# Rebalancing of the late top-k rounds and rescheduling of the first paired-product session's opening steps across SP, PE, Pool, ACT and DVE

A Trainium2 kernel in raw Bass, reviewed for correctness before it was run.

## The reference

~~~python
import jax, jax.numpy as jnp
from jax import lax
import numpy as np
D_MODEL = 1024
BATCH = 1
SEQ = 1024
DEPTH = 2
N_HEADS_A = 8
HEAD_DIM = 64
WIDTH_A = N_HEADS_A * HEAD_DIM
N_IDX_HEADS = 8
IDX_DIM = 32
TOPK_MAX = 256
Q_BLOCK = 128
IDX_SCALE = (N_IDX_HEADS ** -0.5) * (IDX_DIM ** -0.5)
N_GROUPS_B = 8
GROUP_DIM_B = 64
WIDTH_B = N_GROUPS_B * GROUP_DIM_B
CHUNK = 128
IN_SPLITS = (WIDTH_A, HEAD_DIM, HEAD_DIM, N_IDX_HEADS * IDX_DIM, IDX_DIM, N_IDX_HEADS, WIDTH_B, WIDTH_B)
IN_WIDTH = WIDTH_A + 2 * HEAD_DIM + N_IDX_HEADS * IDX_DIM + IDX_DIM + N_IDX_HEADS + 2 * WIDTH_B
CONV_WIDTH = 31
D_FF = 4 * D_MODEL
ROPE_THETA = 10000.0
EPS = 1e-6
N_EVEN = (DEPTH + 1) // 2
N_ODD = DEPTH // 2
kernel_name = "hybrid_dsa_gmlp_conformer_block"
def rms_norm(x, g):
    xf = x.astype(jnp.float32)
    y = xf * lax.rsqrt(jnp.mean(xf * xf, axis=-1, keepdims=True) + EPS)
    return (y * g.astype(jnp.float32)).astype(x.dtype)
def rope(x, positions):
    d = x.shape[-1]
    half = d // 2
    inv_freq = ROPE_THETA ** (-jnp.arange(half, dtype=jnp.float32) * 2.0 / d)
    ang = positions.astype(jnp.float32)[..., None] * inv_freq
    cos = jnp.cos(ang)[:, :, None, :]
    sin = jnp.sin(ang)[:, :, None, :]
    xf = x.astype(jnp.float32)
    x1, x2 = xf[..., :half], xf[..., half:]
    out = jnp.concatenate([x1 * cos - x2 * sin, x2 * cos + x1 * sin], axis=-1)
    return out.astype(x.dtype)
def split_columns(z, sizes):
    outs, start = [], 0
    for s in sizes:
        outs.append(z[..., start:start + s])
        start += s
    return outs
def dsa_attention(q, k, v, qi, ki, wi):
    B, S = q.shape[0], q.shape[1]
    topk = min(TOPK_MAX, S // 4)
    nb = S // Q_BLOCK
    key_pos = jnp.arange(S)
    ki32 = ki.astype(jnp.float32)
    def to_blocks(a):
        return a.reshape((B, nb, Q_BLOCK) + a.shape[2:]).swapaxes(0, 1)
    def block_fn(args):
        blk, qb, qib, wib = args
        t = blk * Q_BLOCK + jnp.arange(Q_BLOCK)
        causal = key_pos[None, :] <= t[:, None]
        logits = jnp.einsum('bqhe,bse->bqhs', qib.astype(jnp.float32), ki32)
        score = jnp.einsum('bqh,bqhs->bqs', wib.astype(jnp.float32), jax.nn.relu(logits))
        score = jnp.where(causal[None], score, -jnp.inf)
        _, idx = lax.top_k(score, topk)
        k_sel = jax.vmap(lambda kk, ii: kk[ii])(k, idx)
        v_sel = jax.vmap(lambda vv, ii: vv[ii])(v, idx)
        valid = idx <= t[None, :, None]
        att = jnp.einsum('bqhd,bqkd->bqhk', qb.astype(jnp.float32),
                         k_sel.astype(jnp.float32)) * (HEAD_DIM ** -0.5)
        att = jnp.where(valid[:, :, None, :], att, -jnp.inf)
        p = jax.nn.softmax(att, axis=-1)
        out = jnp.einsum('bqhk,bqkd->bqhd', p, v_sel.astype(jnp.float32))
        return out.astype(qb.dtype)
    out = lax.map(block_fn, (jnp.arange(nb), to_blocks(q), to_blocks(qi), to_blocks(wi)))
    return out.swapaxes(0, 1).reshape(B, S, -1)
def spatial_gating(uv, g_v, w_s, b_s):
    B, S = uv.shape[0], uv.shape[1]
    u, vv = uv[..., :WIDTH_B], uv[..., WIDTH_B:]
    vv = rms_norm(vv, g_v)
    vv = vv.reshape(B, S // CHUNK, CHUNK, N_GROUPS_B, GROUP_DIM_B)
    w = w_s * jnp.tril(jnp.ones((CHUNK, CHUNK), dtype=w_s.dtype))[None]
    sv = jnp.einsum('gij,bcjgd->bcigd', w, vv) + b_s.T[None, None, :, :, None]
    return u * sv.reshape(B, S, WIDTH_B)
def even_layer(x, positions, g_norm, w_in, g_q, g_k, g_kidx, g_vb, w_s, b_s, w_out):
    B, S, _ = x.shape
    h = rms_norm(x, g_norm)
    z = h @ w_in
    q, k, v, qi, ki, wi, u, vb = split_columns(z, IN_SPLITS)
    q = rope(rms_norm(q.reshape(B, S, N_HEADS_A, HEAD_DIM), g_q), positions)
    k = rope(rms_norm(k, g_k)[:, :, None, :], positions)[:, :, 0]
    qi = rope(qi.reshape(B, S, N_IDX_HEADS, IDX_DIM), positions)
    ki = rope(rms_norm(ki, g_kidx)[:, :, None, :], positions)[:, :, 0]
    wi = wi * IDX_SCALE
    a_out = dsa_attention(q, k, v, qi, ki, wi)
    b_out = spatial_gating(jax.nn.gelu(jnp.concatenate([u, vb], axis=-1)), g_vb, w_s, b_s)
    return x + jnp.concatenate([a_out, b_out], axis=-1) @ w_out
def odd_layer(x, g_norm, w_pw1, w_dw, b_dw, g_conv, w_pw2):
    h = rms_norm(x, g_norm)
    z = h @ w_pw1
    y = z[..., :D_MODEL] * jax.nn.sigmoid(z[..., D_MODEL:])
    y = lax.conv_general_dilated(
        y, w_dw[:, None, :].astype(y.dtype), window_strides=(1,),
        padding=[(CONV_WIDTH - 1, 0)], dimension_numbers=('NWC', 'WIO', 'NWC'),
        feature_group_count=D_MODEL) + b_dw
    y = jax.nn.silu(rms_norm(y, g_conv))
    return x + y @ w_pw2
def channel_mixer(x, g_norm, w1, w2):
    h = rms_norm(x, g_norm)
    return x + jnp.square(jax.nn.relu(h @ w1)) @ w2
def setup_inputs(seed: int = 0) -> dict:
    key = jax.random.key(seed)
    ks = jax.random.split(key, 24)
    f32 = jnp.float32
    nrm = lambda k, shape, scale: jax.random.normal(k, shape, f32) * scale
    gain = lambda k, shape: 1.0 + 0.05 * jax.random.normal(k, shape, f32)
    x = jax.random.normal(ks[0], (BATCH, SEQ, D_MODEL), f32)
    offs = jax.random.randint(ks[1], (BATCH, 1), 0, 1024, dtype=jnp.int32)
    positions = (offs + jnp.arange(SEQ, dtype=jnp.int32)[None, :]).astype(jnp.int32)
    return {
        "x": x,
        "positions": positions,
        "ev_g_norm": gain(ks[2], (N_EVEN, D_MODEL)),
        "ev_w_in": nrm(ks[3], (N_EVEN, D_MODEL, IN_WIDTH), D_MODEL ** -0.5),
        "ev_g_q": gain(ks[4], (N_EVEN, HEAD_DIM)),
        "ev_g_k": gain(ks[5], (N_EVEN, HEAD_DIM)),
        "ev_g_kidx": gain(ks[6], (N_EVEN, IDX_DIM)),
        "ev_g_vb": gain(ks[7], (N_EVEN, WIDTH_B)),
        "ev_w_s": nrm(ks[8], (N_EVEN, N_GROUPS_B, CHUNK, CHUNK), 0.5 * CHUNK ** -0.5),
        "ev_b_s": 1.0 + nrm(ks[9], (N_EVEN, N_GROUPS_B, CHUNK), 0.05),
        "ev_w_out": nrm(ks[10], (N_EVEN, WIDTH_A + WIDTH_B, D_MODEL), (WIDTH_A + WIDTH_B) ** -0.5),
        "od_g_norm": gain(ks[11], (N_ODD, D_MODEL)),
        "od_w_pw1": nrm(ks[12], (N_ODD, D_MODEL, 2 * D_MODEL), D_MODEL ** -0.5),
        "od_w_dw": nrm(ks[13], (N_ODD, CONV_WIDTH, D_MODEL), CONV_WIDTH ** -0.5),
        "od_b_dw": nrm(ks[14], (N_ODD, D_MODEL), 0.01),
        "od_g_conv": gain(ks[15], (N_ODD, D_MODEL)),
        "od_w_pw2": nrm(ks[16], (N_ODD, D_MODEL, D_MODEL), D_MODEL ** -0.5),
        "ff_g_norm": gain(ks[17], (DEPTH, D_MODEL)),
        "ff_w1": nrm(ks[18], (DEPTH, D_MODEL, D_FF), D_MODEL ** -0.5),
        "ff_w2": nrm(ks[19], (DEPTH, D_FF, D_MODEL), 0.5 * D_FF ** -0.5),
    }
def reference(x, positions, ev_g_norm, ev_w_in, ev_g_q, ev_g_k, ev_g_kidx, ev_g_vb,
              ev_w_s, ev_b_s, ev_w_out, od_g_norm, od_w_pw1, od_w_dw, od_b_dw,
              od_g_conv, od_w_pw2, ff_g_norm, ff_w1, ff_w2):
    for layer in range(DEPTH):
        i = layer // 2
        if layer % 2 == 0:
            x = even_layer(x, positions, ev_g_norm[i], ev_w_in[i], ev_g_q[i], ev_g_k[i],
                           ev_g_kidx[i], ev_g_vb[i], ev_w_s[i], ev_b_s[i], ev_w_out[i])
        else:
            x = odd_layer(x, od_g_norm[i], od_w_pw1[i], od_w_dw[i], od_b_dw[i],
                          od_g_conv[i], od_w_pw2[i])
        x = channel_mixer(x, ff_g_norm[layer], ff_w1[layer], ff_w2[layer])
    return x
_drawn_inputs = setup_inputs
def setup_inputs(seed=0):
    import zlib
    import numpy as np
    out = dict(_drawn_inputs(seed))
    spreads = {}
    factors = {'ev_g_q': 8.0,
     'ev_g_k': 8.0,
     'ev_g_kidx': 5.064,
     'ev_g_vb': 7.143,
     'od_b_dw': 6.855,
     'ev_b_s': 4.107,
     'od_g_norm': 3.249,
     'od_g_conv': 3.043}
    for name, (base, spread) in spreads.items():
        noise = np.random.default_rng([zlib.crc32(name.encode()), seed]).standard_normal(out[name].shape)
        drawn = base * np.exp(spread * noise) if base else spread * noise
        out[name] = __import__('jax').numpy.asarray(drawn.astype(out[name].dtype))
    for name, factor in factors.items():
        out[name] = (out[name] * factor).astype(out[name].dtype)
    return out
~~~

## The kernel before

This version passed the check below.

Parts that the change does not touch are left out, as marked.

~~~python
from contextlib import ExitStack
import numpy as np
import concourse.bass as bass
from concourse import mybir
ALU = mybir.AluOpType
ACT = mybir.ActivationFunctionType
F32 = mybir.dt.float32
F32R = mybir.dt.float32r
I32 = mybir.dt.int32
AX_X = mybir.AxisListType.X
P = 128
SEQ = 1024
D = 1024
KT = D // P
HALF = 512
HT = HALF // P
HEADS, HD = 8, 64
IH, ID = 8, 32
TOPK = 256
ROUNDS = TOPK // 8
GROUPS, GD = 8, 64
IDX_SCALE = (IH ** -0.5) * (ID ** -0.5)
CONV = 31
EPS = 1e-6
K0, QI0, WI0, V0 = 0, 96, 352, 360
KH = HD // 2 + ID // 2
C0 = 424
CHUNK_COLS = [C0, 512, 512, 512]
KV, QC, UC, VC = range(4)
ORDER = ((KV, QC, UC, VC), (KV, UC, VC, QC))
NSTEP = 32
NEG = -1e30
TAKEN = -3e38
G_EV, G_FF0, G_OD, G_CONV, G_FF1, B_DW = range(6)
ZB = 16
WOUT, FF0, PW1, PW2, FF1 = ZB, ZB + 8, ZB + 72, ZB + 88, ZB + 96
EARLY = (2, 3, 6, 7)
SOLO0, SOLO = 3, 1
PRE = 3
NBLOCK = ZB + 160
STAGES = [("wout", 0, WOUT, 8), ("ff0", 0, FF0, 16 * SOLO0), ("wout", 1, WOUT, 8), ("pw1", 0, PW1, 16),
# ... lines 42 to 44 left out
FIRST = {}
# ... lines 46 to 49 left out
NUNIT = _n
AHEAD = 3
NORM_AT, Q_AT = (3, 2), 6
CAT_AT = ((2, 5), (1, 4))
LAST_CAT_AT = 7
# ... lines 55 to 60 left out
IN_FLIGHT = (4, 2)
KEYS_TURN = {(5, 3): 0, (6, 1): 1, (6, 7): 2, (7, 6): 3, (19, 1): 4, (20, 1): 5, (21, 1): 6, (22, 1): 7}
QI_TURN = {(7, 2): 2, (8, 6): 3, (20, 7): 4, (24, 0): 5}
LOGIT_PLAN = {8: 4, 9: 4, 10: 4, 11: 4, **{at: 3 for at in range(21, 31)}, 31: 2}
LATE = 6
QI_LATE = {25: 6, 27: 7}
TOPK_PLAN = {11: 1, 12: 1, 13: 1, 14: 1, 15: 1, 18: 1, 23: 1, 24: 1}
TOPK_BESIDE = (12, 13, 14, 15, 20, 21, 22, 23)
LEFT_OUT = P // 8
assert sum(TOPK_PLAN.values()) + len(TOPK_BESIDE) == LEFT_OUT
TOPK_ALONE = (25, 25, 26, 26, 27, 27, 29)
TOPK_HEADS = (13, 16, 21)
SPLIT_BEHIND = (16, 19, 23)
STEPS_01 = 2 * (LEFT_OUT + ROUNDS)
ROUNDS_67 = 19
LATE_GROUPS = [(4, 5)] * ROUNDS + [(6, 7)] * ROUNDS_67 + [(6,)] * (ROUNDS - ROUNDS_67)
LATE_SLOTS = {**{a: 1 for a in range(34, 55) if a not in (42, 50)}, **{a: 2 for a in (36, 37, 43, 45, 51, 53, 54)}}
assert sum(LATE_SLOTS.values()) == 2 * (ROUNDS - ROUNDS_67)
def late_groups_at(u, end):
    cost = [sum(t + 1.5 for t in tiles) for tiles in LATE_GROUPS]
    at = [sum(cost[:n + 1]) * end / sum(cost) for n in range(len(cost))]
    return [tiles for tiles, when in zip(LATE_GROUPS, at) if u < when <= u + 1]
LATE_STEPS = [(t, take) for tiles in LATE_GROUPS for take in range(2) for t in tiles]
LATE_STEPS += [(7, take) for _ in range(ROUNDS - ROUNDS_67) for take in range(2)]
def late_step_before(n):
    return max((at for at in range(n) if LATE_STEPS[at][0] % 2 == LATE_STEPS[n][0] % 2), default=None)
def late_steps_through(t):
    return STEPS_01 + 1 + max(at for at, (tile, _) in enumerate(LATE_STEPS) if tile == t)
X_SQUARES = {9: (0, 1), 10: (2, 3, 4), 11: (5, 6, 7)}
SPATIAL_AT = {(14, -1): 0, (15, -1): 1, (16, -1): 2, (19, -1): 3, (26, 0): 4, (27, 2): 5, (28, 2): 6, (29, -1): 7}
Q_FIRST = (29, -1)
SLOTS_AT = {(29, 2): 0, (29, 5): 1, (30, 0): 2, (30, 3): 3, (30, 6): 4, (31, 0): 5, (31, 3): 6, (31, 6): 7}
QI_ROTATE = {4: 2, 6: 3, 19: 4, 20: 5, 27: 6, 28: 7}
Q_ROTATE = {8: 0, 11: 1, 29: 2, 31: 3}
LOGIT_TILES = [(t, h, c0, min(c0 + HALF, P * (t + 1))) for t in range(2, 8) for h in range(IH)
# ... lines 96 to 102 left out
def turned_at(half, a):
    if a in (32, 33, 34) and half:
        return 32 if a == 32 else None
    b = a - 2 if half else a - 1 if a <= HEADS else a - 3
    first = 32 * half if half or a <= HEADS else HEADS
    return b if first <= b < 32 * half + 32 else None
def summed_at(half, a):
    if a in (34, 35) and half:
        return 32 if a == 34 else None
    b = a - 3 if half else a - 2 if a <= HEADS + 1 else a - 4
    first = 32 * half if half or a <= HEADS + 1 else HEADS
    return b if first <= b < 32 * half + 32 else None
def slots_of(half):
# ... lines 116 to 127 left out
TOPK_BEFORE = {sum(IH * ((t + 4) // 4) for t in range(2, 6)) - back: n for back, n in {6: 2, 5: 1, 3: 1, 2: 1, 1: 1}.items()}
# ... lines 129 to 152 left out
TR = transposition_groups()
CATS = [n for key, n in TR.items() if key[0] == "cat"]
LOGITS = [0, 0, 0]
# ... lines 156 to 158 left out
UPS = {("ff0", 0): 0, ("ff0", 1): 8 * SOLO0, ("ff1", 0): FF0_HIDDEN, ("ff1", 1): FF0_HIDDEN + 8 * SOLO}
HIDDEN = FF0_HIDDEN + 16 * SOLO
def chunks_of(stage):
    return range(SOLO if stage == "ff1" else SOLO0)
PAIRS = [(FF0, q) for q in range(SOLO0, 4)] + [(FF1, q) for q in range(SOLO, 4)]
EARLY_PAIRS = 4 - SOLO0
TERMS = 7
A11, A12, S1, S2, S3, A22, S4 = range(TERMS)
PAIRED_STAGES = 2 * len(PAIRS)
PRODUCTS = [(n, term) for n in range(PAIRED_STAGES) for term in range(TERMS)
            if n % 2 or n < 2 * EARLY_PAIRS or term not in (A11, A12)]
START = [4 * min(v for v, (at, _) in enumerate(PRODUCTS) if at == n) for n in range(PAIRED_STAGES)]
SESSION = [0, START[2 * EARLY_PAIRS], 4 * len(PRODUCTS)]
UNITS_BEFORE = [FIRST["pw1", 0], NUNIT]
READS = {A11: ((0, 0),), A12: ((0, 1),), S1: ((1, 0), (1, 1)), S2: ((0, 0),), S3: ((0, 0), (1, 0)), A22: ((1, 1),),
         S4: ((0, 1),)}
W_SUMS = (S1, S2, S3, S4)
B_SUMS = (S1, S2, S3, A22)
STARTS = (A11, A12, S1)
COPIED = (S1, S2, A22)
W_AHEAD = 6
# ... lines 180 to 190 left out
W_LOADS = [(m, pair_block(stage_of(2 * m)) + 2 * m % 4 + 4 * lower, late)
           for m in range(SESSION[2] // 2) for lower, late in READS[term_of(2 * m)]]
W_SLOTS = 4
SESSION_LOADS = [sum(2 * m < first for m, _, _ in W_LOADS) for first in SESSION]
# ... lines 195 to 205 left out
SQUARE_AT = {(A12, 0): 0, (A12, 1): 2, (S3, 0): 12, (S3, 1): 14, (A22, 0): 16, (A22, 1): 18, (S4, 0): 19, (S4, 1): 21}
SQUARES = [(n, term, z) for n in range(0, PAIRED_STAGES, 2) for term, z in sorted(SQUARE_AT, key=SQUARE_AT.get)
# ... lines 208 to 214 left out
EARLY_INPUT_AT = (9, 8, 7, 6, 4, 3, 2, 1)
CONV_IN = {("ff0", 1): "conv0", ("ff1", 0): "conv1"}
CONSTS = 3
CONSTS_IN = 16 * 4
CREDIT = 2
CONV_BANK = 4
ON_POOL = {2: CONV}
CONV_ORDER = ([(k, ct) for group in ((0, 1, 2), (3, 4, 5), (6, 7)) for k in range(CONV) for ct in group],
              [(k, ct) for group in ((0, 1), (3, 4), (5, 6, 7)) for k in range(CONV) for ct in group
               if k >= ON_POOL.get(ct, 0)])
BANK_OF_TILE = ((0, 1, 2, 0, 1, 2, 0, 1), (0, 1, 0, 2, 0, 1, 2, 0))
POOL_TAPS = [(k, ct) for ct in ON_POOL for k in range(1, ON_POOL[ct])]
# ... lines 227 to 236 left out
PRE_TAPS = [3, 3, 3, 2, 2, 2, 1, 1]
# ... lines 238 to 242 left out
PRE_FROM = FF1_FROM + sum(FF1_TAPS)
# ... lines 244 to 247 left out
SQUARED = (range(8), (0, 1, 3, 4, 2, 5, 6, 7))
SQUARED_AT = ([0, 0, 1, 1, 1, 1, 2, 2], [2] * 4)
PRE_SWISH = {(1, 1, 2): 0, (1, 1, 3): 1, (2, 0, 0): 2, (2, 0, 1): 3, (2, 0, 2): 4, (2, 0, 3): 5, (2, 1, 0): 6, (2, 1, 1): 7}
# ... lines 251 to 261 left out
def build(nc, x_t, positions, inv_freq, weights, gains, g_head, g_vb, w_s, b_s, w_dw, out_t):
    with ExitStack() as ctx:
# ... lines 264 to 267 left out
        KB = 1024
# ... lines 269 to 379 left out
        x_kept = nc.dram_tensor("x_kept", (P, KT, HALF), F32)
        x_early = [nc.dram_tensor(f"x_early{half}", (P, KT, HALF), F32) for half in range(2)]
        m1_kept = nc.dram_tensor("m1_kept", (P, 4 * PRE, HALF), F32)
        c11_kept = nc.dram_tensor("c11_kept", (P, 4 * PRE, HALF), F32)
# ... lines 384 to 389 left out
        psum = nc.alloc_psum_tensor("psum", [P, 8, HALF], F32)
# ... lines 391 to 406 left out
        def sem(name):
            return ctx.enter_context(nc.semaphore(name))
# ... lines 409 to 508 left out
        PREPS = ["z0", "z1", "ff0_0", "pw1_0", "ff0_1", "pw1_1", "ff1_0", "ff1_1"]
        PREP = {name: n for n, name in enumerate(PREPS)}
        SUMS = ["z0", "z1", "ff0_0", "ff0_1", "pw1_0", "pw1_1", "ff1_0", "ff1_1"]
        SUM = {name: n for n, name in enumerate(SUMS)}
        STATS = ["z0", "z1", "ff0_0", "ff0_1", "pw1_0", "conv0", "pw1_1", "ff1_0", "conv1", "ff1_1"]
        STAT = {name: n for n, name in enumerate(STATS)}
        MEANS = [s for s in STATS if s[0] != "z"]
        MEAN = {name: n for n, name in enumerate(MEANS)}
        OPERAND = {("ff0", 0): (h_buf, hid_buf), ("pw1", 0): (h_buf, None), ("ff0", 1): (hid_buf, h_buf),
# ... lines 518 to 586 left out
        def b_split(v, part, j):
            return b_first[:, part, j, :] if v == 0 else hid_buf[:, part, 4 * (v % 2) + j, :]
        def b_halves(v, z, part):
            return b_first[:, part, 2 * z:2 * z + 2, :] if v == 0 else hid_buf[:, part, b_tiles(v, z), :]
        def b_block(n, row, col):
            whole = pair_hid[:, col] if n % 2 else (h_first, h_second)[col][:]
            return lambda z: whole[:, 4 * row + 2 * z:4 * row + 2 * z + 2, :]
        def b_source(v, z):
            n, term = PRODUCTS[v]
            if term in (A11, A12):
# ... lines 597 to 604 left out
        def _(sp):
# ... lines 606 to 647 left out
            def c11_load(i):
# ... lines 649 to 651 left out
                else:
                    sp.wait_ge(b_lo, 2 * PRODUCTS.index((n - 1, A11)) + 2)
                    sp.wait_ge(b_sum, b_sums_through(PRODUCTS.index((n - 1, S1))))
                sp.dma_start(pair_hid[:, 0, 0:4, :], c11_kept[:, 4 * i:4 * i + 4, :]).then_inc(c11_back, 16)
# ... lines 656 to 666 left out
            def pair_loads(session):
                for n in range(SESSION_LOADS[session], SESSION_LOADS[session + 1]):
                    m, block_index, late = W_LOADS[n]
                    at, nth = n % W_SLOTS, n - SESSION_LOADS[session]
                    stage, term = PRODUCTS[m // 2]
                    if n == loads_of(m)[0] and m % 2 == 0:
# ... lines 673 to 676 left out
                        if session and stage % 2 and term == A11 and stage // 2 + 1 < len(PAIRS):
                            m1_load(stage // 2 + 1 - EARLY_PAIRS)
                    if nth < 2:
                        sp.wait_ge(lo_up, 32 + UNITS_BEFORE[session])
                    elif nth < W_SLOTS and session:
                        sp.wait_ge(hid_lo, CREDIT + HIDDEN)
                    elif nth < W_SLOTS:
                        sp.wait_ge(qk_masked, 64)
                    else:
                        user = W_LOADS[n - W_SLOTS][0]
                        if term_of(2 * user) in W_SUMS:
                            sp.wait_ge(w_summed, w_sums_through(user))
                        else:
                            sp.wait_ge(w_lo, user + 1)
                    src = weights[block_index:block_index + 2, :, 4 * late:4 * late + 4, :].rearrange("a p k n -> p a k n")
                    sp.dma_start(w_tile[at], src).then_inc(w_tile_in[at], 16)
                    if session == 0 and nth == W_SLOTS - 1:
                        keep_second_input()
                if session == 0:
                    for n in range(SESSION_LOADS[1] - W_SLOTS, SESSION_LOADS[1] - 2):
                        user = W_LOADS[n][0]
                        if term_of(2 * user) in W_SUMS:
                            sp.wait_ge(w_summed, w_sums_through(user))
                        else:
                            sp.wait_ge(w_lo, user + 1)
            for name, half, first_block, count in STAGES:
                first = FIRST[name, half]
                if name == "pre":
                    for j in range(count):
# ... lines 706 to 763 left out
        def _(pe):
# ... lines 765 to 944 left out
            def attention(half):
                first, end = FIRST["wout", half], 32 * half + 32
                for a in slots_of(half)[0 if half else HEADS:]:
                    attention_slot(a, half)
                    if a == end + 1:
                        pe.wait_ge(cat_lo, 8 * half + 7)
                        pe.wait_ge(qk_masked, end)
                        gated_half(first, 0)
                gated_half(first + 1, 1)
# ... lines 954 to 1026 left out
                                nc.tensor.matmul(psum[:, r, :], hi, operand[:, 0, k, :], start=k == 0, stop=False,
                                                 skip_group_check=True)
                                nc.tensor.matmul(psum[:, r, :], hi, operand[:, 1, k, :], start=False, stop=False,
                                                 skip_group_check=True)
                                mm = nc.tensor.matmul(psum[:, r, :], lo, operand[:, 0, k, :], start=False,
                                                      stop=k % 4 == 3, skip_group_check=True)
                            mm.then_inc(unit_up if kh else m1_up, 1)
                            if (i, kh, r) == (1, 1, 0):
                                mean_of("conv1", sum_lo)
            def pair_products(session):
                for g in range(SESSION[session], SESSION[session + 1]):
                    v, term, p = g // 4, term_of(g), g % 4
                    if g == 2:
                        mean_of("ff0_1", sum_lo)
                    pe.wait_ge(w_lo, g // 2 + 1)
                    before = before_in_bank(g)
                    if session and stage_of(g) % 2 == 0 and term == S2:
                        pe.wait_ge(m1_seeded, 4 * (stage_of(g) // 2 - EARLY_PAIRS) + p + 1)
                    elif before is not None:
                        pe.wait_ge(product_copied if copied(before) else product_read, reads_through(before, copied(before)))
                    elif session == 0 and term == A11:
                        pe.wait_ge(unit_read, UNITS_BEFORE[0] - 3 + p)
                    elif session == 0 and p == 3:
                        pe.wait_ge(h_second_up, KT + 1)
                    cols = slice(p * P, (p + 1) * P)
                    for j in range(4):
                        if p == 0 and j % 2 == 0:
                            pe.wait_ge(b_lo, 2 * v + j // 2 + 1)
                        row = w_rows(g).start + j
                        acc, hi, lo = product_bank(g), w_buf[:, 0, row, cols], w_buf[:, 1, row, cols]
# ... lines 1057 to 1091 left out
        def _(pool):
# ... lines 1093 to 1105 left out
            def split_lo(w, src, dst_hi, dst_lo, done=lo_up):
                pool.wait_ge(hi_up, w + 1)
                nc.gpsimd.tensor_tensor(dst_lo, src, dst_hi.bitcast(F32), ALU.subtract).then_inc(done, 1)
            chain = [3]
            def link(ins):
# ... lines 1111 to 1116 left out
            T = nc.gpsimd.tensor_tensor
# ... lines 1118 to 1129 left out
            def index_queries(s, t):
# ... lines 1131 to 1138 left out
                link(nc.gpsimd.tensor_copy(qi_stack[:, :, 0, :], q))
                T(qi_stack[:, :, 1, :], q, qi_stack[:, :, 0, :].bitcast(F32), ALU.subtract).then_inc(qi_done, 1)
            def queries(s, t):
                pool.wait_ge(z_read, s + 1)
# ... lines 1143 to 1201 left out
            def split_queries(t):
                pool.wait_ge(q_split, t)
                pool.wait_ge(tr_up, TR["q", t - 1, 1] + 1)
                stack, q = stack_of(t), q_tok[:, t]
                link(nc.gpsimd.tensor_scalar(q, q, -(HD ** -0.5), None, ALU.mult))
                link(nc.gpsimd.tensor_copy(stack[:, :, 0, :], q))
                T(stack[:, :, 1, :], q, stack[:, :, 0, :].bitcast(F32), ALU.subtract).then_inc(q_split, 1)
            def mask(t):
                pool.wait_ge(topk_step, late_steps_through(t))
                nc.gpsimd.tensor_scalar(score[t][:], score[t][:], 0.9 * TAKEN, -NEG, ALU.is_gt, ALU.mult
                                        ).then_inc(late_mask, 1)
            def first_low_weights(m):
                pool.wait_ge(w_hi, m + 1)
                T(w_pair(m, 1), w_source(m), w_pair(m, 0).bitcast(F32), ALU.subtract).then_inc(w_lo, 1)
            def first_low_activations(v, z):
                pool.wait_ge(b_hi, 2 * v + z + 1)
                pool.wait_ge(b_lo, 2 * v + z)
                T(b_halves(v, z, 1), b_source(v, z), b_halves(v, z, 0).bitcast(F32), ALU.subtract).then_inc(b_lo, 1)
            def add_taps(first, count):
                for n in range(first, first + count):
                    k, ct = POOL_TAPS[n]
                    pool.wait_ge(conv_scaled, n + 1)
                    if k == 1:
                        pool.wait_ge(conv_first, 1 + list(ON_POOL).index(ct))
                    if n:
                        pool.wait_ge(conv_pool, n)
                    T(c_buf[:, ct, :], c_buf[:, ct, :], scaled_tap(n), ALU.add).then_inc(conv_pool, 1)
            def units(first, count, job=None, last=False, taps=None, taps_from=0):
                def group(i):
                    for r in range(4):
                        if not (last and isinstance(i, int) and i == count // 4 - 1 and r >= 4 - AHEAD):
                            split_main(first + 4 * i + r + AHEAD, (r + AHEAD) % 4)
                        if job:
# ... lines 1235 to 1245 left out
            def mlp(stage, half, hidden):
                first, ups = FIRST[stage, half], UPS[stage, half]
                for q in chunks_of(stage):
                    def hidden_lo(i, r):
# ... lines 1250 to 1252 left out
                        nc.gpsimd.tensor_tensor(flat(hidden, 1, k), s_ring[:, r % 2],
                                                flat(hidden, 0, k).bitcast(F32), ALU.subtract).then_inc(hid_lo, 1)
                    if q == 0 and (stage, half) == ("ff1", 0):
                        done = sum(PW1_POOL + PW2_POOL)
# ... lines 1257 to 1261 left out
            def swish_lo(half, dst):
                def job(i, r):
# ... lines 1264 to 1266 left out
                    nc.gpsimd.tensor_tensor(flat(dst, 1, k), v_ring[:, r % 2], flat(dst, 0, k).bitcast(F32),
                                            ALU.subtract).then_inc(act_lo, 1)
                return job
            for name, half, _, count in STAGES:
# ... lines 1271 to 1273 left out
                elif name == "pre":
                    swish = swish_lo(1, h_buf)
                    for i in range(PRE):
                        for kh in range(2):
                            for r in range(4):
                                if (i, kh, r) == (0, 0, 0):
                                    split_main(first + 3, 3)
                                if kh and (r < 3 or i < PRE - 1):
                                    split_main(first + 4 * i + 4 + r, r)
                                if (i, kh, r) in PRE_SWISH:
                                    k = PRE_SWISH[i, kh, r]
                                    swish(k // 4, k % 4)
                elif (name, half) == ("wout", 1):
                    for t in range(5, 8):
                        split_queries(t)
                        mask(t)
                    units(first, 8, last=True)
                    for m in range(3):
                        first_low_weights(m)
                    for z in range(2):
                        first_low_activations(1, z)
                    first_low_weights(3)
                elif name == "pw1":
                    if half == 0:
                        for r in range(AHEAD):
                            split_main(first + r, r)
                        pool.wait_ge(b_lo, 2 * PRODUCTS.index((2 * EARLY_PAIRS - 2, S4)) + 2)
                        nc.gpsimd.memset(y_buf[:, :, 0:CONV - 1], 0.0).then_inc(y_up, 1)
                    else:
                        pool.wait_ge(conv_step, CONV * KT)
                        nc.gpsimd.tensor_copy(y_buf[:, :, 0:CONV - 1], y_buf[:, :, HALF:HALF + CONV - 1]
                                              ).then_inc(y_up, 1)
                    def gated(part):
# ... lines 1307 to 1327 left out
        def _(act):
# ... lines 1329 to 1337 left out
            def square(n0, k, ring, src):
                n = n0 + k
                if not isinstance(n, int) or n >= 2:
                    wait_apart(act, prep_sum, n - 1, passed_s)
                nc.scalar.activation(ring, src, ACT.Square).then_inc(prep_sq, 1)
# ... lines 1343 to 1530 left out
            def scale_taps(first, count):
                for n in range(first, first + count):
# ... lines 1533 to 1541 left out
                    nc.scalar.activation(scaled_tap(n), yflat(ct, k), ACT.Copy, scale=wdw[:, ct, k:k + 1]
                                         ).then_inc(conv_scaled, 1)
            def root_of(name):
                act.wait_ge(stat_up, STAT[name] + 1)
                nc.scalar.activation(root[:], psum[:, 7, :], ACT.Abs_reciprocal_sqrt).then_inc(root_up, 1)
# ... lines 1547 to 1595 left out
            def conv_squares(half):
# ... lines 1597 to 1606 left out
                return job
            def split_weights(m):
                session = session_of(2 * m)
                if m - SESSION[session] // 2 < 4:
# ... lines 1611 to 1615 left out
                else:
                    n = loads_of(m)[0]
                    act.wait_ge(w_tile_in[n % W_SLOTS], 16 * (n // W_SLOTS + 1))
                nc.scalar.activation(w_pair(m, 0), w_source(m), ACT.Copy).then_inc(w_hi, 1)
            def split_activations(v, z):
                n, term = PRODUCTS[v]
                session = session_of(4 * v)
# ... lines 1623 to 1639 left out
                else:
                    act.wait_ge(h_first_up, KT * session + 4 * (term == A12) + 2 * z + 2)
                nc.scalar.activation(b_halves(v, z, 0), b_source(v, z), ACT.Copy).then_inc(b_hi, 1)
            def pre(first):
                act.wait_ge(act_lo, CREDIT + 8)
# ... lines 1645 to 1676 left out
            def mlp(stage, half, hidden, following):
                first, ups = FIRST[stage, half], UPS[stage, half]
                for q in chunks_of(stage):
# ... lines 1680 to 1697 left out
                    if (stage, half) == ("ff1", 1):
# ... lines 1699 to 1701 left out
                        for v in range(SESSION[1] // 4, SESSION[1] // 4 + 2):
                            for z in range(2):
                                split_activations(v, z)
                        continue
                    job = None
# ... lines 1707 to 1719 left out
            def square_second(first):
                n0 = KT * SUM["ff0_1"]
                def job(i, r):
                    k = 4 * i + r
# ... lines 1724 to 1726 left out
            def split_first(i, r):
                if i and r < 2:
                    split_activations(0, r)
                if i and r == 2:
                    split_weights(0)
            def copy_product(g):
                act.wait_ge(product_up, g + 1)
# ... lines 1734 to 1754 left out
            def early_input(k):
                act.wait_ge(product_read, reads_through(START[2 * EARLY_PAIRS - 1] + 4 * (A12, A22)[k // 4] + k % 4, False))
                act.wait_ge(b_sum, b_sums_through(PRODUCTS.index((2 * EARLY_PAIRS - 1, (S1, A22)[k // 4]))))
                if k >= 4:
                    act.wait_ge(b_lo, 2 * PRODUCTS.index((2 * EARLY_PAIRS - 1, S4)) + 2)
                prep(k, flat(xt[0], None, k), h_buf, G_OD)
            def early_squares():
                for k in range(KT):
                    act.wait_ge(product_read, reads_through(START[2 * EARLY_PAIRS - 1] + 4 * (A12, A22)[k // 4] + k % 4, False))
                    square(KT * SUM["pw1_0"], k, sq_ring[:, k % 2], flat(xt[0], None, k))
            def pair_splits(session):
                first, end = SESSION[session], SESSION[session + 1]
                for m in range(first // 2, first // 2 + W_AHEAD // 2):
                    if session or m:
                        split_weights(m)
                    if session == 0 and m:
                        split_activations(1, m - 1)
                for g in range(first, end):
                    v, p = g // 4 + 1, g % 4
                    if g == 2:
                        root_of("ff0_1")
                    if g > first and copied(g - 1):
                        copy_product(g - 1)
                    if session and stage_of(g) % 2 == 0 and term_of(g) == S1:
                        seed(stage_of(g), p)
                    if p in (1, 2) and v >= first // 4 + 2 and 4 * v < end:
                        split_activations(v, p - 1)
                    if g % 2 == 0 and g + W_AHEAD < end:
                        split_weights((g + W_AHEAD) // 2)
                    for n, term, z in SQUARES:
                        if square_step(n, term, z) == g:
                            square_hidden(n, term, z)
                    if session == 0 and end - g in EARLY_INPUT_AT:
                        early_input(EARLY_INPUT_AT.index(end - g))
                    if session == 0 and end - g <= AHEAD:
                        m = UNITS_BEFORE[0] + AHEAD - (end - g)
                        act.wait_ge(product_up, g)
                        split_main(m, m % 4, 15 + m // 2)
                if session == 0:
                    act.wait_ge(product_up, end)
                    early_squares()
            for name, half, _, count in STAGES:
# ... lines 1797 to 1848 left out
        def _(dve):
            V = nc.vector
# ... lines 1851 to 1926 left out
            TWO_PI = 2 * np.pi
# ... lines 1928 to 1930 left out
            MAGIC = 1.5 * 2 ** 23
# ... lines 1932 to 2197 left out
            def convolve(half, first_step, end_step):
                for n in range(first_step, end_step):
                    k, ct = CONV_ORDER[half][n]
                    acc, before = psum[:, CONV_BANK + BANK_OF_TILE[half][ct], :], tap_before_in_bank(half, n)
                    if before is not None:
                        dve.wait_ge(conv_step, taps_before(half) + before + 1)
                    if k == 0:
# ... lines 2205 to 2224 left out
                        V.tensor_tensor(psum[:, 7, :], psum[:, 7, :], v_ring[:, at % 2], ALU.add).then_inc(conv_sum, 1)
                return job
            def swish_arg(half):
                def job(i, r):
                    k = 4 * i + r
                    n = 8 * half + k
                    dve.wait_ge(act_silu, CREDIT + n - 1)
                    V.scalar_tensor_tensor(out=u_ring[:, r % 2], in0=flat(c_buf, None, k), scalar=gflat(G_CONV, k),
                                           in1=conv_bc[:], op0=ALU.mult, op1=ALU.mult).then_inc(act_in, 1)
                return job
            def low_activations(v, z):
                dve.wait_ge(b_hi, 2 * v + z + 1)
                if v == 2:
                    dve.wait_ge(b_lo, 4)
                V.tensor_tensor(b_halves(v, z, 1), b_source(v, z), b_halves(v, z, 0).bitcast(F32), ALU.subtract
                                ).then_inc(b_lo, 1)
            def low_weights(m):
                dve.wait_ge(w_hi, m + 1)
                if m == 4:
                    dve.wait_ge(w_lo, 4)
                V.tensor_tensor(w_pair(m, 1), w_source(m), w_pair(m, 0).bitcast(F32), ALU.subtract).then_inc(w_lo, 1)
            def sum_weights(m):
                term = term_of(2 * m)
                if term not in W_SUMS:
                    return
                tiles = [w_tile[n % W_SLOTS] for n in loads_of(m)]
                for n in loads_of(m):
                    dve.wait_ge(w_tile_in[n % W_SLOTS], 16 * (n // W_SLOTS + 1))
                user = product_before(m // 2, {S1: S4, S2: S1, S3: S3, S4: S2}[term])
                if user is not None:
                    dve.wait_ge(w_lo, 2 * user + m % 2 + 1)
                dst = w_source(m)
                if term in (S1, S3):
                    ins = V.tensor_tensor(dst, tiles[0], tiles[1], ALU.add if term == S1 else ALU.subtract)
                elif term == S2:
                    ins = V.tensor_tensor(dst, dst, tiles[0], ALU.subtract)
                else:
                    ins = V.tensor_tensor(dst, tiles[0], dst, ALU.subtract)
                ins.then_inc(w_summed, 1)
            def sum_activations(v, z):
                n, term = PRODUCTS[v]
                b11, b12, b21, b22 = (b_block(n, row, col)(z) for row in range(2) for col in range(2))
# ... lines 2267 to 2272 left out
                elif term == S2:
                    dve.wait_ge(h_second_up, 2 * KT * (session_of(4 * v) + 1))
                dst = b_source(v, z)
                if term == S1:
                    user = product_before(v, A22)
                    if user is not None:
                        dve.wait_ge(b_sum, b_sums_through(user) - 1 + z)
                    if n % 2 and session_of(4 * v):
                        dve.wait_ge(c11_back, 16 * (n // 2 - EARLY_PAIRS + 1))
                    left, right = b12, b11
                elif term == S2:
                    dve.wait_ge(b_lo, 2 * (v - 1) + z + 1)
                    left, right = b22, dst
                else:
                    dve.wait_ge(product_up, 4 * (v - 1))
                    left, right = (b22, b12) if term == S3 else (b21, b_kept[:, 2 * z:2 * z + 2, :])
                V.tensor_tensor(dst, left, right, ALU.subtract).then_inc(b_sum, 1)
            def normalise_second(k, rms):
                V.tensor_tensor(h_second[:, k, :], h_second[:, k, :], rms[:], ALU.mult).then_inc(h_second_up, 1)
# ... lines 2292 to 2332 left out
            def mlp(stage, half, following):
# ... lines 2334 to 2348 left out
                for q in chunks_of(stage):
# ... lines 2350 to 2383 left out
                    if (stage, half) == ("ff0", 1):
# ... lines 2385 to 2388 left out
                        for r in range(8 if last else 16):
# ... lines 2390 to 2395 left out
                            if last:
                                squares(r // 4, r % 4)
                        if not last:
                            continue
                    else:
# ... lines 2401 to 2403 left out
                    if q == chunks_of(stage)[-1]:
# ... lines 2405 to 2408 left out
                        if (stage, half) == ("ff1", 1):
                            residual = add_residual(down, half)
                            for r in range(8):
                                residual(r // 4, r % 4)
                                v, m = SESSION[1] // 4, SESSION[1] // 2
                                if r in (3, 4):
                                    for z in range(2):
                                        low_activations(v + r - 3, z)
                                if r in (1, 3):
                                    for z in range(2):
                                        sum_activations(v + r // 2, z)
                                if r == 5:
                                    sum_weights(m)
                                    sum_weights(m + 1)
                                if r == 6:
                                    low_weights(m)
                                    sum_weights(m + 2)
                            continue
                        units(down, 8, add_residual(down, half), final(half, *following) if following else None)
# ... lines 2428 to 2437 left out
                dve.wait_ge(product_read, reads_through(g - 1, False))
                if g < SESSION[1] and half:
                    dve.wait_ge(x_early_saved[1], 16)
                x = xt[half][:, row + p]
                V.tensor_tensor(x, x, product_bank(g), ALU.add).then_inc(product_read, 1)
            def early_input(k):
                n = KT * PREP["pw1_0"] + k
                prep_low(n, k, flat(xt[0], None, k), h_buf, G_OD)
            def pair_sums(session):
                first, end = SESSION[session], SESSION[session + 1]
                if session == 0:
                    split_sums("ff0_1")
                    sum_weights((2 + W_AHEAD) // 2)
                    norm_of("ff0_1", rms_second)
                    for k in range(4):
                        normalise_second(k, rms_second)
                for g in range(first, end):
                    v, p = g // 4 + 1, g % 4
                    if session == 0 and g in (5, 6):
                        normalise_second(2 * g - 6, rms_second)
                        normalise_second(2 * g - 5, rms_second)
                    if v >= first // 4 + 2 and 4 * v < end:
                        if p == 0 and PRODUCTS[v][1] in B_SUMS:
                            sum_activations(v, 0)
                            sum_activations(v, 1)
                        if p in (1, 2):
                            low_activations(v, p - 1)
                    if p % 2 and g - 1 + W_AHEAD < end:
                        if g > 1:
                            low_weights((g - 1 + W_AHEAD) // 2)
                        if g + 1 + W_AHEAD < end and (session or g > 1):
                            sum_weights((g + 1 + W_AHEAD) // 2)
                    if session == 0 and end - g in EARLY_INPUT_AT:
                        early_input(EARLY_INPUT_AT.index(end - g))
                    if not copied(g):
                        dve.wait_ge(product_up, g + 1)
                        (read_output if stage_of(g) % 2 else read_hidden)(g)
            for name, half, _, count in STAGES:
# ... lines 2476 to 2496 left out
                elif name == "wout":
                    dve.wait_ge(x_full, 32)
                    clear_sum(psum[:, 7, :])
                    residual, n0 = add_residual(first, half), KT * SUM["ff0_1"]
                    for m in range(8):
                        residual(m // 4, m % 4)
# ... lines 2503 to 2509 left out
                        if m in (5, 6):
                            low_activations(0, m - 5)
                    add_squares(n0 + 7, 1, psum[:, 7, :])
                    pair_sums(0)
# ... lines 2514 to 2567 left out
def kernel(**inputs):
# ... lines 2569 to 2612 left out
    args = [nc.dram_tensor(name, a.shape, mybir.dt.from_np(a.dtype), kind="ExternalInput").ap()
            for name, a in arrays.items()]
    out_t = nc.dram_tensor("out_t", (KT, P, SEQ), F32, kind="ExternalOutput").ap()
# ... lines 2616 to 2619 left out
~~~

## The change

The change aims to shorten the opening of the first Strassen-style product session. The first low-part subtractions move from Pool to DVE, the `ff0_1` mean and root come earlier so that `h_second` is normalised sooner, and the third product's activation sums and low parts are made ahead of their former place. The save of the second input is issued after the twelfth weight load instead of the fourth, so early weight tiles do not queue behind it. Two more rounds of tile 7's top-k move out of the first half's MLP into the second half's attention slots.

~~~diff
--- before.py
+++ after.py
@@ -71,11 +71,11 @@
 TOPK_ALONE = (25, 25, 26, 26, 27, 27, 29)
 TOPK_HEADS = (13, 16, 21)
 SPLIT_BEHIND = (16, 19, 23)
 STEPS_01 = 2 * (LEFT_OUT + ROUNDS)
-ROUNDS_67 = 19
+ROUNDS_67 = 17
 LATE_GROUPS = [(4, 5)] * ROUNDS + [(6, 7)] * ROUNDS_67 + [(6,)] * (ROUNDS - ROUNDS_67)
-LATE_SLOTS = {**{a: 1 for a in range(34, 55) if a not in (42, 50)}, **{a: 2 for a in (36, 37, 43, 45, 51, 53, 54)}}
+LATE_SLOTS = {**{a: 1 for a in range(33, 55) if a not in (42, 50)}, **{a: 2 for a in (36, 37, 38, 40, 43, 45, 46, 51, 53, 54)}}
 assert sum(LATE_SLOTS.values()) == 2 * (ROUNDS - ROUNDS_67)
 def late_groups_at(u, end):
     cost = [sum(t + 1.5 for t in tiles) for tiles in LATE_GROUPS]
     at = [sum(cost[:n + 1]) * end / sum(cost) for n in range(len(cost))]
@@ -689,9 +689,9 @@
                         else:
                             sp.wait_ge(w_lo, user + 1)
                     src = weights[block_index:block_index + 2, :, 4 * late:4 * late + 4, :].rearrange("a p k n -> p a k n")
                     sp.dma_start(w_tile[at], src).then_inc(w_tile_in[at], 16)
-                    if session == 0 and nth == W_SLOTS - 1:
+                    if session == 0 and nth == 3 * W_SLOTS - 1:
                         keep_second_input()
                 if session == 0:
                     for n in range(SESSION_LOADS[1] - W_SLOTS, SESSION_LOADS[1] - 2):
                         user = W_LOADS[n][0]
@@ -1035,9 +1035,9 @@
                                 mean_of("conv1", sum_lo)
             def pair_products(session):
                 for g in range(SESSION[session], SESSION[session + 1]):
                     v, term, p = g // 4, term_of(g), g % 4
-                    if g == 2:
+                    if g == 1:
                         mean_of("ff0_1", sum_lo)
                     pe.wait_ge(w_lo, g // 2 + 1)
                     before = before_in_bank(g)
                     if session and stage_of(g) % 2 == 0 and term == S2:
@@ -1212,12 +1212,8 @@
                                         ).then_inc(late_mask, 1)
             def first_low_weights(m):
                 pool.wait_ge(w_hi, m + 1)
                 T(w_pair(m, 1), w_source(m), w_pair(m, 0).bitcast(F32), ALU.subtract).then_inc(w_lo, 1)
-            def first_low_activations(v, z):
-                pool.wait_ge(b_hi, 2 * v + z + 1)
-                pool.wait_ge(b_lo, 2 * v + z)
-                T(b_halves(v, z, 1), b_source(v, z), b_halves(v, z, 0).bitcast(F32), ALU.subtract).then_inc(b_lo, 1)
             def add_taps(first, count):
                 for n in range(first, first + count):
                     k, ct = POOL_TAPS[n]
                     pool.wait_ge(conv_scaled, n + 1)
@@ -1287,12 +1283,10 @@
                     for t in range(5, 8):
                         split_queries(t)
                         mask(t)
                     units(first, 8, last=True)
-                    for m in range(3):
-                        first_low_weights(m)
-                    for z in range(2):
-                        first_low_activations(1, z)
+                    first_low_weights(0)
+                    pool.wait_ge(w_lo, 3)
                     first_low_weights(3)
                 elif name == "pw1":
                     if half == 0:
                         for r in range(AHEAD):
@@ -1763,17 +1757,19 @@
                     act.wait_ge(product_read, reads_through(START[2 * EARLY_PAIRS - 1] + 4 * (A12, A22)[k // 4] + k % 4, False))
                     square(KT * SUM["pw1_0"], k, sq_ring[:, k % 2], flat(xt[0], None, k))
             def pair_splits(session):
                 first, end = SESSION[session], SESSION[session + 1]
-                for m in range(first // 2, first // 2 + W_AHEAD // 2):
-                    if session or m:
+                if session:
+                    for m in range(first // 2, first // 2 + W_AHEAD // 2):
                         split_weights(m)
-                    if session == 0 and m:
-                        split_activations(1, m - 1)
+                else:
+                    split_weights(1)
+                    root_of("ff0_1")
+                    split_activations(1, 0)
+                    split_weights(2)
+                    split_activations(1, 1)
                 for g in range(first, end):
                     v, p = g // 4 + 1, g % 4
-                    if g == 2:
-                        root_of("ff0_1")
                     if g > first and copied(g - 1):
                         copy_product(g - 1)
                     if session and stage_of(g) % 2 == 0 and term_of(g) == S1:
                         seed(stage_of(g), p)
@@ -2233,16 +2229,14 @@
                                            in1=conv_bc[:], op0=ALU.mult, op1=ALU.mult).then_inc(act_in, 1)
                 return job
             def low_activations(v, z):
                 dve.wait_ge(b_hi, 2 * v + z + 1)
-                if v == 2:
-                    dve.wait_ge(b_lo, 4)
                 V.tensor_tensor(b_halves(v, z, 1), b_source(v, z), b_halves(v, z, 0).bitcast(F32), ALU.subtract
                                 ).then_inc(b_lo, 1)
             def low_weights(m):
                 dve.wait_ge(w_hi, m + 1)
-                if m == 4:
-                    dve.wait_ge(w_lo, 4)
+                if m in (1, 4):
+                    dve.wait_ge(w_lo, m)
                 V.tensor_tensor(w_pair(m, 1), w_source(m), w_pair(m, 0).bitcast(F32), ALU.subtract).then_inc(w_lo, 1)
             def sum_weights(m):
                 term = term_of(2 * m)
                 if term not in W_SUMS:
@@ -2446,18 +2440,27 @@
             def pair_sums(session):
                 first, end = SESSION[session], SESSION[session + 1]
                 if session == 0:
                     split_sums("ff0_1")
-                    sum_weights((2 + W_AHEAD) // 2)
+                    low_weights(1)
                     norm_of("ff0_1", rms_second)
+                    low_activations(1, 0)
+                    low_weights(2)
+                    low_activations(1, 1)
                     for k in range(4):
                         normalise_second(k, rms_second)
+                    sum_weights(4)
+                    for z in range(2):
+                        sum_activations(2, z)
                 for g in range(first, end):
                     v, p = g // 4 + 1, g % 4
                     if session == 0 and g in (5, 6):
                         normalise_second(2 * g - 6, rms_second)
                         normalise_second(2 * g - 5, rms_second)
-                    if v >= first // 4 + 2 and 4 * v < end:
+                    if session == 0 and g == 3:
+                        low_activations(2, 0)
+                        low_activations(2, 1)
+                    if v >= first // 4 + 2 + (session == 0) and 4 * v < end:
                         if p == 0 and PRODUCTS[v][1] in B_SUMS:
                             sum_activations(v, 0)
                             sum_activations(v, 1)
                         if p in (1, 2):
~~~

## The check

The check is the build for the chip, then a run in the instruction-level simulator with its race detector on. The run must end, and the outputs must be finite and agree with the reference within bounds. The ways it can end:

A. it passes
B. a data race: two accesses to the same memory (SBUF, PSUM or DRAM) that nothing orders, a PSUM bank conflict among them
C. a semaphore race: a wait that different increments can meet, or an increment or clear that is not ordered with a wait and can change what the wait sees
D. deadlock or hang: instructions wait on each other for ever, whether the build finds the cycle, the simulator stops, or the run times out
E. NaN or inf turns up in an output or on the way
F. wrong values: finite, but they differ from the reference by more than the check allows
G. a read of memory that was never written or still holds another tile's data, or an access out of bounds
H. the build refuses the kernel: no space, an operand or instruction that the hardware rules do not allow, or a check of the builder such as low-precision accumulation
I. the chip stops the program with an error

## The review, before the run

**Top-k rebalancing.** `LATE_SLOTS` has 20 base slots (33..54 without 42 and 50) plus 10 doubled ones. That is 30 = 2*(32-17), so the assertion holds. `LATE_STEPS` keeps 128+68+30+30 = 256 entries, and `late_steps_through` is derived from the list. Slot 33 is named by `turned_at` for half 1. That DVE's attention loop for half 1 includes it cannot be seen; if it did not, `mask(7)` would wait for ever.

**`keep_second_input` at nth 11.** Load 11 reuses the tile of load 7 (m=5, S1), so it waits for `sum_weights(5)`. The DVE write to `xt[1]` is guarded by `x_early_saved[1]` and comes only in stage 1 (g >= 28). Later placement alone is safe.

**`w_lo`.** The order is Pool m=0, DVE m=1 (waits 1), DVE m=2, Pool m=3 (waits 3), DVE m=4 (waits 4). The increments are totally ordered, so there is no semaphore race.

**`b_lo`.** Among the increments shown, all now come from DVE in program order, so dropping the v==2 wait is sound.

**Mean and root.** PE at g=0 needs `w_lo` 1 and `b_lo` 2, and neither depends on the root. `mean_of` at g=1 needs `split_sums`, which DVE issues first. ACT's `root_of` then passes, and DVE's `norm_of` follows. The prologue's `low_weights(1)`, `low_activations(1, z)` and `low_weights(2)` each have their ACT producer in `pair_splits` before the loop. This part closes.

**`sum_weights(4)`.** Loads 4 and 5 need `w_lo` 1 and 2, both already reached.

**`sum_activations(2, z)`.** S1 takes `b12` and `b11`, rows 0..3 of the two inputs. `normalise_second` for k 0..3 precedes it on DVE.

**Low activations of v=2 at DVE g=3.** This place deserves the least trust. `low_activations(2, 0)` waits `dve.wait_ge(b_hi, 2 * v + z + 1)`, that is `b_hi >= 5`. ACT supplies 1 and 2 from `split_first`, and 3 and 4 from the prologue's `split_activations(1, z)`. The fifth is `split_activations(2, 0)`.

The ACT loop issues it under `if p in (1, 2) and v >= first // 4 + 2`. With v = g//4+1, v=2 and p=1 mean g=5, and the second half comes at g=6. The change did not move these.

ACT's order up to there is:
- g=0: `split_weights(3)`
- g=2: `split_weights(4)`
- g=4: `split_weights(5)`
- g=5: `split_activations(2, 0)`

m=5 belongs to g=10 and 11, so v=2 and term S1, which is in `W_SUMS`. Its source is the buffer that `sum_weights(5)` writes. The wait line is omitted, but ACT cannot correctly copy it before that sum: `w_summed` must reach 2.

DVE issues `sum_weights((g + 1 + W_AHEAD) // 2)` with value 5 only at g=3 (g+7 = 10). That statement is in the `if p % 2` block. The new block

`if session == 0 and g == 3: low_activations(2, 0)`

stands above it in the same trip. Only `sum_weights(4)` was hoisted ahead of the loop.

The cycle is:
1. DVE at g=3 waits for `b_hi` 5 from ACT at g=5.
2. ACT is held at g=4 in `split_weights(5)`, waiting for the sum of m=5.
3. DVE would issue that sum only after the wait it is held on.

Both engines run in program order, so neither moves. In the earlier version DVE reached `low_activations(2, 0)` at g=5, after `sum_weights(5)` at g=3, and the cycle was absent.

PE can finish A12 at most. It then stops at g=8, where `w_lo >= 5` needs `low_weights(4)`, also behind the blocked DVE instruction. SP stops at load 11, which waits for the same sum, so `keep_second_input` is never issued.

**Other classes.** Nothing before this point shows an unordered access: bank 7's next product (g=7) waits for `h_second_up >= KT + 1`, which follows the root read. Shapes, dtypes and arithmetic are unchanged.

Chances: A 4%, B 2%, C 2%, D 89%, E 0.5%, F 1%, G 0.5%, H 0.5%, I 0.5%.

Forecast: D.

## The result

The version deadlocked.

~~~text
DeadlockException: Deadlock detected!
simulate(): machine quiescent with 12 timeline(s) still parked — deadlock:
  core 0 I-13049: parked on SemWait { wait: SyncWait { sync_type: semaphore, id: 122, ant_name: Some("hi_up"), wait_mode: sem_ge_imm, wait_value: Some(97), wait_reg: None }, receive_overhead_ns: 35 }
  core 0 I-13051: parked on DeviceAcquire { device: Engine { engine: Pool, component: WAIT_STAGE }, role: OTHER, parts: DeviceParts { mask: 65535, mode: 0 } }
  core 0 I-13053: parked on DeviceAcquire { device: Engine { engine: Pool, component: WAIT_STAGE }, role: OTHER, parts: DeviceParts { mask: 65535, mode: 0 } }
  core 0 I-13055: parked on DeviceAcquire { device: Engine { engine: Pool, component: WAIT_STAGE }, role: OTHER, parts: DeviceParts { mask: 65535, mode: 0 } }
  core 0 I-13057: parked on DeviceAcquire { device: Engine { engine: Pool, component: WAIT_STAGE }, role: OTHER, parts: DeviceParts { mask: 65535, mode: 0 } }
  core 0 I-15770: parked on SemWait { wait: SyncWait { sync_type: semaphore, id: 187, ant_name: Some("w_summed"), wait_mode: sem_ge_imm, wait_value: Some(2), wait_reg: None }, receive_overhead_ns: 8 }
  core 0 I-15772: parked on DeviceAcquire { device: Engine { engine: Activation, component: WAIT_STAGE }, role: OTHER, parts: DeviceParts { mask: 65535, mode: 0 } }
  core 0 I-20284: parked on SemWait { wait: SyncWait { sync_type: semaphore, id: 192, ant_name: Some("b_hi"), wait_mode: sem_ge_imm, wait_value: Some(5), wait_reg: None }, receive_overhead_ns: 7 }
  core 0 I-20286: parked on DeviceAcquire { device: Engine { engine: DVE, component: WAIT_STAGE }, role: OTHER, parts: DeviceParts { mask: 65535, mode: 0 } }
  core 0 I-20288: parked on DeviceAcquire { device: Engine { engine: DVE, component: WAIT_STAGE }, role: OTHER, parts: DeviceParts { mask: 65535, mode: 0 } }
  core 0 I-510: parked on SemWait { wait: SyncWait { sync_type: semaphore, id: 187, ant_name: Some("w_summed"), wait_mode: sem_ge_imm, wait_value: Some(2), wait_reg: None }, receive_overhead_ns: 0 }
  core 0 I-5530: parked on SemWait { wait: SyncWait { sync_type: semaphore, id: 189, ant_name: Some("w_lo"), wait_mode: sem_ge_imm, wait_value: Some(5), wait_reg: None }, receive_overhead_ns: 12 }
  Core 0: DVE waits for ACT, ACT waits for DVE.
  The program has branches, so an instruction said to be still to come may never run.
  Core 0: DVE is stuck at I-20284 (TensorTensor, kernel.py:2233): b_hi (Sem192) is 4 and must be >= 5. ACT I-15773 (Activation, kernel.py:1636) would add 1, but comes 2 instructions after I-15770, where ACT is stuck; 95 more instructions would add to it.
[cut]
~~~

## The repair

A later version passed the same check. Against the failing version:

~~~diff
--- before.py
+++ after.py
@@ -1767,19 +1767,22 @@
                     split_activations(1, 0)
                     split_weights(2)
                     split_activations(1, 1)
                 for g in range(first, end):
                     v, p = g // 4 + 1, g % 4
                     if g > first and copied(g - 1):
                         copy_product(g - 1)
                     if session and stage_of(g) % 2 == 0 and term_of(g) == S1:
                         seed(stage_of(g), p)
-                    if p in (1, 2) and v >= first // 4 + 2 and 4 * v < end:
+                    if session == 0 and g == 4:
+                        split_activations(2, 0)
+                        split_activations(2, 1)
+                    if p in (1, 2) and v >= first // 4 + 2 + (session == 0) and 4 * v < end:
                         split_activations(v, p - 1)
                     if g % 2 == 0 and g + W_AHEAD < end:
                         split_weights((g + W_AHEAD) // 2)
                     for n, term, z in SQUARES:
                         if square_step(n, term, z) == g:
                             square_hidden(n, term, z)
                     if session == 0 and end - g in EARLY_INPUT_AT:
                         early_input(EARLY_INPUT_AT.index(end - g))
                     if session == 0 and end - g <= AHEAD:
@@ -2450,30 +2453,30 @@
                         normalise_second(k, rms_second)
                     sum_weights(4)
                     for z in range(2):
                         sum_activations(2, z)
                 for g in range(first, end):
                     v, p = g // 4 + 1, g % 4
                     if session == 0 and g in (5, 6):
                         normalise_second(2 * g - 6, rms_second)
                         normalise_second(2 * g - 5, rms_second)
-                    if session == 0 and g == 3:
-                        low_activations(2, 0)
-                        low_activations(2, 1)
                     if v >= first // 4 + 2 + (session == 0) and 4 * v < end:
                         if p == 0 and PRODUCTS[v][1] in B_SUMS:
                             sum_activations(v, 0)
                             sum_activations(v, 1)
                         if p in (1, 2):
                             low_activations(v, p - 1)
                     if p % 2 and g - 1 + W_AHEAD < end:
                         if g > 1:
                             low_weights((g - 1 + W_AHEAD) // 2)
+                        if g == 3:
+                            low_activations(2, 0)
+                            low_activations(2, 1)
                         if g + 1 + W_AHEAD < end and (session or g > 1):
                             sum_weights((g + 1 + W_AHEAD) // 2)
                     if session == 0 and end - g in EARLY_INPUT_AT:
                         early_input(EARLY_INPUT_AT.index(end - g))
                     if not copied(g):
                         dve.wait_ge(product_up, g + 1)
                         (read_output if stage_of(g) % 2 else read_hidden)(g)
             for name, half, _, count in STAGES:
                 first = FIRST[name, half]
~~~

## Which parts matter

Each of these was run through the same check:

- only the part of the repair at lines 1776 to 1776 (from `if p in (1, 2) and v >= first // 4 + 2 and 4 * v < end:`) of the failing version: passed the check
- only the part of the repair at lines 2459 to 2461 (from `if session == 0 and g == 3:`) of the failing version: deadlocked, as before
- only the part of the repair at lines 2471 to 2471 (from `if g + 1 + W_AHEAD < end and (session or g > 1):`) of the failing version: deadlocked, as before

## Why

The fault is the new block in DVE's `pair_sums`: `if session == 0 and g == 3:` followed by `low_activations(2, 0)` and `low_activations(2, 1)`. DVE's wait moved earlier, while ACT's matching splits stayed where they were.

**DVE order at g=3.** The new block comes first, and `low_activations(2, 0)` waits for `b_hi >= 2*2+0+1 = 5`. Only after it, in `if p % 2`, come `low_weights(4)` and then `sum_weights((3+1+6)//2) = sum_weights(5)`.

**ACT order.** The prologue leaves `b_hi` at 4: two increments from `split_first` for v=0 and two from `split_activations(1, z)`. In the loop, `split_weights((g + W_AHEAD) // 2)` gives m=3 at g=0, m=4 at g=2 and m=5 at g=4. `split_activations(2, 0)` comes at g=5 (v=2, p=1) and `split_activations(2, 1)` at g=6.

**The cycle.** m=5 serves g=10 and 11, hence v=2 and term S1, which is in `W_SUMS`. It needs the second `w_summed` increment, made by `sum_weights(5)`. DVE holds that increment behind its own wait, and ACT holds the fifth `b_hi` behind `split_weights(5)`.

The tool reports the same thing. ACT is parked on `w_summed` value 2. DVE is parked with "b_hi (Sem192) is 4 and must be >= 5". The missing increment "comes 2 instructions after I-15770, where ACT is stuck". Counting lines through the diff, kernel.py:2233 is the `tensor_tensor` of `low_activations` and kernel.py:1636 is the activation in `split_activations`.

The other stops are victims:
- The wait for `w_lo` 5 fits PE at g=8, since `low_weights(4)` lies behind the blocked DVE instruction.
- The second wait for `w_summed` 2 fits SP at load 10, which reuses the tile of load 6 (m=5).
- Pool's `hi_up` 97 fits a weight split of the next stage; the code that would confirm this is left out.

Before the change DVE reached `low_activations(2, 0)` at g=5, after `sum_weights(5)` at g=3, so no cycle existed.

**The repair.** The ACT hunk alone passed. It issues `split_activations(2, 0)` and `split_activations(2, 1)` at g=4 ahead of `split_weights(5)`, and starts the general rule at v=3 so that they are not issued twice. Their inputs do not lie behind DVE's wait, because `sum_activations(2, z)` stands in DVE's prologue. DVE therefore gets `b_hi` 5 and 6, goes on to `sum_weights(5)`, and ACT follows. This is a cure: it reverses an edge of the cycle and removes no wait. Both halves have to move as long as DVE's calls stand above `sum_weights(5)`. With only z=0 moved, DVE would stop at `b_hi >= 6` for a split still behind `split_weights(5)` (not run).

The two DVE hunks do not cure it. Each alone deadlocked:
- Adding the calls lower down leaves the old block in place, so the same wait remains.
- Removing the old block alone leaves no call for v=2. By reading, DVE would then stop at g=8 in `sum_activations(3, 0)`, waiting for a `b_lo` of 5 that it never supplies. Where that run actually stopped is not printed.

Together they only put `low_weights(4)` before `low_activations(2, z)`. Both calls still precede `sum_weights(5)`, so without the ACT hunk the cycle would remain (not run).

Because the ACT hunk alone passed, the rest of the change also passes the check: the top-k rebalancing, the later `keep_second_input`, and the earlier mean and root. Moving DVE's two calls after `sum_weights(5)` looks like another cure (not run). The evidence says nothing about what any of these orders costs in time.

## On a chip

Yes: each engine runs its own instruction stream, and the Trainium skill's "PSUM — Partial Sum Buffer" says the ScalarE and VectorE queues are strict FIFO, so neither could step past its wait. The skill's "Debugging Trainium Hangs" lists an unsatisfiable set of semaphore waits as a cause of kernel hangs, so the run would end in a timeout. No chip run is shown.

## The review in hindsight

The review named the cause and the right letter. The deciding step was to place both sides in code order. It saw that the new DVE block "stands above" the `if p % 2` block holding `sum_weights(5)`. It also saw that ACT issues `split_weights(5)` at g=4, before `split_activations(2, 0)` at g=5. It deduced the `w_summed` wait although that line is left out, and the tool showed exactly that wait with value 2. Its prediction that PE stops on `w_lo >= 5` fits the report as well.

One count is off: "SP stops at load 11, which waits for the same sum". By `READS`, m=0 to 3 take one load each, m=4 takes loads 4 and 5, and m=5 takes loads 6 and 7. Load 10 therefore already reuses a tile of m=5, and SP stops there. `keep_second_input` stays unissued either way, so the verdict is untouched.

## What to carry to other kernels

When a wait is moved earlier on one engine, find the instruction that meets it on the other engine. List everything that engine must finish first, and check that none of it depends on work the waiter issues after the new wait. Hoisting a consumer can require hoisting its producer too: here moving the ACT splits alone passed, while each DVE part alone still deadlocked. In software-pipelined loops with different look-aheads, write out the actual trip numbers and the order of statements inside a trip, since the cycle here turned on one block standing above another in the same trip.
